# A change to a kernel

A Trainium2 kernel in Tile. Each change is traced through the code before it is run; then its result is given, and at the end why.

## The inputs

From the reference program:

~~~python
D_MODEL = 2048
BATCH = 1
SEQ = 256
DEPTH = 1
N_META = 16
POOL_WIDTH = D_MODEL
POOL_WINDOWS = (2, 4, 8, 16)
N_POOL_GROUPS = len(POOL_WINDOWS)
POOL_GROUP = POOL_WIDTH // N_POOL_GROUPS
CONV_WIDTH = D_MODEL
CONV_K = 3
N_BRANCHES = 2
FFN_HIDDEN = ((8 * D_MODEL // 3 + 255) // 256) * 256
IN_PROJ_WIDTH = POOL_WIDTH + 3 * CONV_WIDTH + N_BRANCHES * D_MODEL
EPS = 1e-6
kernel_name = "hybrid_pool_shortconv_gated_block"
_drawn_inputs = setup_inputs
def setup_inputs(seed: int = 0) -> dict:
    key = jax.random.key(seed)
    ks = jax.random.split(key, 16)
    f32 = jnp.float32
    nrm = lambda k, shape, scale: jax.random.normal(k, shape, f32) * scale
    return {
        "x": nrm(ks[0], (BATCH, SEQ, D_MODEL), 1.0),
        "meta_tokens": nrm(ks[1], (N_META, D_MODEL), 1.0),
        "norm_mix_g": 1.0 + nrm(ks[2], (D_MODEL,), 0.02),
        "w_in": nrm(ks[3], (D_MODEL, IN_PROJ_WIDTH), D_MODEL ** -0.5),
        "b_gate": nrm(ks[4], (N_BRANCHES * D_MODEL,), 0.02),
        "pool_w": nrm(ks[5], (N_POOL_GROUPS, POOL_GROUP, POOL_GROUP), POOL_GROUP ** -0.5),
        "pool_scale": 1.0 + nrm(ks[6], (POOL_WIDTH,), 0.02),
        "conv_w": nrm(ks[7], (CONV_K, CONV_WIDTH), CONV_K ** -0.5),
        "conv_out_w": nrm(ks[8], (CONV_WIDTH, D_MODEL), CONV_WIDTH ** -0.5),
        "w_o": nrm(ks[9], (D_MODEL, D_MODEL), D_MODEL ** -0.5),
        "norm_ffn_g": 1.0 + nrm(ks[10], (D_MODEL,), 0.02),
        "w_gate_up": nrm(ks[11], (D_MODEL, 2 * FFN_HIDDEN), D_MODEL ** -0.5),
        "w_down": nrm(ks[12], (FFN_HIDDEN, D_MODEL), FFN_HIDDEN ** -0.5),
        "norm_final_g": 1.0 + nrm(ks[13], (D_MODEL,), 0.02),
    }
def setup_inputs(seed=0):
    import zlib
    import numpy as np
    out = dict(_drawn_inputs(seed))
    spreads = {}
    factors = {'norm_mix_g': 2.862,
     'b_gate': 8.0,
     'pool_scale': 26.689,
     'norm_ffn_g': 14.405,
     'norm_final_g': 7.683}
    for name, (base, spread) in spreads.items():
        noise = np.random.default_rng([zlib.crc32(name.encode()), seed]).standard_normal(out[name].shape)
        drawn = base * np.exp(spread * noise) if base else spread * noise
        out[name] = __import__('jax').numpy.asarray(drawn.astype(out[name].dtype))
    for name, factor in factors.items():
        out[name] = (out[name] * factor).astype(out[name].dtype)
    return out
~~~

## The kernel

This version passes the check below.

~~~python
from contextlib import ExitStack
import concourse.bass as bass
import concourse.tile as tile
from concourse import mybir
from concourse._compat import with_exitstack
from concourse.masks import make_identity
F32 = mybir.dt.float32
F32R = mybir.dt.float32r
AF = mybir.ActivationFunctionType
ALU = mybir.AluOpType
PSUM = bass.MemoryType.PSUM
P = 128
D = 2048
KT = D // P
NMETA = 16
SEQ = 256
T = NMETA + SEQ
HALO = 2
NH = SEQ + HALO
WINDOWS = (2, 4, 8, 16)
GT = KT // len(WINDOWS)
FF = 5632
FT = FF // P
EPS = 1e-6
CH = 8
HEAD = CH // 2
LOADS_AHEAD = 4
SPLITS_AHEAD = 2
BW = 4
BC = BW * P
NC = D // BC
NB = SEQ // P
FC = FF // BC
C_GMIX, C_CONV, C_GFFN = 0, 16, 64
NCONST = 80
CPAD = 96
SPAD = 34
TPAD = 320
T0 = TPAD - T
@with_exitstack
def block_kernel(ctx: ExitStack, tc: tile.TileContext, xT, xn, gfin, consts, spread, weights, out):
    nc = tc.nc
    one = ctx.enter_context(tc.tile_pool(name="one", bufs=1))
    apool = ctx.enter_context(tc.tile_pool(name="apool", bufs=1))
    wraw = ctx.enter_context(tc.tile_pool(name="wraw", bufs=5))
    whi = ctx.enter_context(tc.tile_pool(name="whi", bufs=3))
    wlo = ctx.enter_context(tc.tile_pool(name="wlo", bufs=3))
    ps = ctx.enter_context(tc.tile_pool(name="ps", bufs=8, space=PSUM))
    scope = ExitStack()
    spool = scope.enter_context(tc.tile_pool(name="spool", bufs=KT))
    early = ExitStack()
    tmp = early.enter_context(tc.tile_pool(name="tmp", bufs=1))
    cst = one.tile([P, CPAD], F32, name="cst")
    xall = one.tile([P, KT, T], F32, name="xall", tag="stream")
    ones = one.tile([P, P], F32, name="ones")
    ident = one.tile([P, P], F32, name="ident")
    nc.scalar.dma_start(out=cst[:, :NCONST], in_=consts)
    nc.vector.memset(ones, 1.0)
    def col(base, j):
        return cst[:, base + j : base + j + 1]
    def bank():
        return ps.tile([P, 512], F32, name="acc")
    def ring(name, n=SEQ):
        return tmp.tile([P, n], F32, name=name, tag="ring", bufs=10)
    def keep(name, slot):
        return tmp.tile([P, NH], F32, name=name, tag=f"keep{slot}")
    dummy = bank()
    for _ in range(WARM):
        nc.tensor.matmul(out=dummy[:, :P], lhsT=ones, rhs=ones, start=True, stop=True)
    make_identity(nc, ident)
    raws, splits = {}, {}
    n_chunks = weights.shape[0]
    def load(c, eng=None, parts=1):
        raw = wraw.tile([P, CH * P], F32, name="raw")
        step = CH * P // parts
        for s in range(0, CH * P, step):
            (eng or nc.sync).dma_start(out=raw[:, s : s + step], in_=weights[c, :, s : s + step])
        raws[c] = raw
    def split_weights(c, parts=1):
        raw = raws.pop(c)
        hi = whi.tile([P, CH * P], F32R, name="hi")
        lo = wlo.tile([P, CH * P], F32R, name="lo")
        step = CH * P // parts
        for s in range(0, CH * P, step):
            q = slice(s, s + step)
            nc.scalar.copy(out=hi[:, q], in_=raw[:, q])
            nc.vector.tensor_tensor(out=lo[:, q], in0=raw[:, q], in1=hi[:, q], op=ALU.subtract)
        splits[c] = hi, lo
    state = {"tile": 0, "loaded": 0, "split": 0}
    def advance(c):
        while state["loaded"] < min(c + LOADS_AHEAD + 1, n_chunks):
            load(state["loaded"])
            state["loaded"] += 1
        while state["split"] < min(c + SPLITS_AHEAD + 1, n_chunks):
            split_weights(state["split"])
            state["split"] += 1
    def next_tile():
        c, i = divmod(state["tile"], CH)
        if i == 0:
            advance(c)
            splits.pop(c - 1, None)
        state["tile"] += 1
        hi, lo = splits[c]
        return hi[:, i * P : (i + 1) * P], lo[:, i * P : (i + 1) * P]
    def next_block():
        c, i = divmod(state["tile"], CH)
        assert i % BW == 0
        if i == 0:
            advance(c)
            splits.pop(c - 1, None)
        state["tile"] += BW
        hi, lo = splits[c]
        return hi[:, i * P : (i + BW) * P], lo[:, i * P : (i + BW) * P]
    def mm_rows(p, a, b, block, first, last):
        hi, lo = block
        t = slice(a.shape[-1] - SEQ + b * P, a.shape[-1] - SEQ + (b + 1) * P)
        nc.tensor.matmul(out=p, lhsT=a[:, 0, t], rhs=hi, start=first, stop=False)
        nc.tensor.matmul(out=p, lhsT=a[:, 0, t], rhs=lo, start=False, stop=False)
        nc.tensor.matmul(out=p, lhsT=a[:, 1, t], rhs=hi, start=False, stop=last)
    def rows(acts, held=0, n=None, before=None):
        ps_ = [bank() for _ in range(NB)]
        n = n or len(acts)
        for k in range(n - held):
            if before and k == n - BW:
                before()
            blk = next_block()
            for b in range(NB):
                mm_rows(ps_[b], acts[k], b, blk, k == 0, k == n - 1)
        kept = []
        for k in range(n - held, n):
            kept.append(next_block())
            mm_rows(ps_[0], acts[k], 0, kept[-1], k == 0, k == n - 1)
        for k, blk in zip(range(n - held, n), kept):
            mm_rows(ps_[1], acts[k], 1, blk, k == 0, k == n - 1)
        return ps_
    def mm_pair(p, a, off, first, last):
        hi, lo = next_tile()
        nc.tensor.matmul(out=p, lhsT=hi, rhs=a[:, :, off : off + SEQ], start=first, stop=False)
        nc.tensor.matmul(out=p[:, :SEQ], lhsT=lo, rhs=a[:, 0, off : off + SEQ], start=False, stop=last)
    def mm_flat(p, a, off, n, first, last):
        hi, lo = next_tile()
        p = p[:, :n]
        nc.tensor.matmul(out=p, lhsT=hi, rhs=a[:, 0, off : off + n], start=first, stop=False)
        nc.tensor.matmul(out=p, lhsT=hi, rhs=a[:, 1, off : off + n], start=False, stop=False)
        nc.tensor.matmul(out=p, lhsT=lo, rhs=a[:, 0, off : off + n], start=False, stop=last)
    def pair(rhs, off=0):
        p = bank()
        for i, a in enumerate(rhs):
            mm_pair(p, a, off, i == 0, i == len(rhs) - 1)
        return p
    def flat(rhs, off, n):
        p = bank()
        for i, a in enumerate(rhs):
            mm_flat(p, a, off, n, i == 0, i == len(rhs) - 1)
        return p
    def join(p):
        b = ring("b")
        nc.scalar.copy(out=b, in_=p[:, SEQ : 2 * SEQ])
        t = ring("t")
        nc.vector.tensor_tensor(out=t, in0=p[:, :SEQ], in1=b, op=ALU.add)
        return t
    def binary(o, a, b, op=ALU.mult):
        nc.vector.tensor_tensor(out=o, in0=a, in1=b, op=op)
        return o
    def split(dst, src, scale=None):
        n = src.shape[-1]
        hi, lo = dst[:, 0, :n], dst[:, 1, :n]
        if scale is None:
            nc.scalar.copy(out=hi, in_=src)
            nc.vector.tensor_tensor(out=lo, in0=src, in1=hi, op=ALU.subtract)
        else:
            nc.scalar.activation(out=hi, in_=src, func=AF.Copy, scale=scale)
            nc.vector.scalar_tensor_tensor(out=lo, in0=src, scalar=scale, in1=hi, op0=ALU.mult, op1=ALU.subtract)
        return dst[:, :, :n]
    def wide(src, scale):
        return split(spool.tile([P, 2, TPAD], F32R, name="xp")[:, :, T0:], src, scale)
    slots = {"a": 20, "b": 16, "x": 8}
    def slot(tag, shape, dt=F32):
        return apool.tile(shape, dt, name="act", tag=tag, bufs=slots[tag])
    def narrow(src, tag):
        return split(slot(tag, [P, 2, SEQ], F32R), src)
    def turn(src, c, make):
        for j in range(0, BW, 2):
            p = bank()
            for i in range(2):
                for b in range(NB):
                    q = i * SEQ + b * P
                    f = slice((j + i) * P, (j + i + 1) * P)
                    nc.tensor.transpose(out=p[:, q : q + P], in_=src[b][:, f], identity=ident)
            for i in range(2):
                make(c * BW + j + i, p[:, i * SEQ : (i + 1) * SEQ])
    def add_square(acc, src, first):
        if first:
            nc.scalar.activation(out=acc, in_=src, func=AF.Square)
            return
        sq = ring("sq", src.shape[-1])
        nc.scalar.activation(out=sq, in_=src, func=AF.Square)
        binary(acc, acc, sq, ALU.add)
    def rsqrt(r, ms, sd, y, y2, m2):
        nc.scalar.activation(out=sd, in_=ms, func=AF.Sqrt)
        nc.vector.reciprocal(out=y, in_=sd)
        nc.vector.tensor_tensor(out=y2, in0=y, in1=y, op=ALU.mult)
        nc.vector.scalar_tensor_tensor(out=m2, in0=ms, scalar=-0.5, in1=y2, op0=ALU.mult, op1=ALU.mult)
        nc.vector.scalar_tensor_tensor(out=r, in0=m2, scalar=1.5, in1=y, op0=ALU.add, op1=ALU.mult)
    def mean(o, p):
        nc.vector.tensor_scalar(out=o, in0=p, scalar1=1.0 / D, scalar2=EPS, op0=ALU.mult, op1=ALU.add)
    def rstd(acc, n, name):
        tot = bank()
        nc.tensor.matmul(out=tot[:, :n], lhsT=ones, rhs=acc, start=True, stop=True)
        ms = ring("ms", n)
        mean(ms, tot[:, :n])
        r = one.tile([P, n], F32, name=name)
        rsqrt(r, ms, ring("sd", n), ring("y", n), ring("y2", n), ring("m2", n))
        return r
    def square_sum(n, name):
        return one.tile([P, n], F32, name=name, tag="ssq")
    xsp = []
    heads = [bank() for _ in range(HEAD)]
    w0 = WINDOWS[0]
    for c in range(KT * HEAD // CH):
        k0 = c * CH // HEAD
        k1 = k0 + CH // HEAD
        parts = 2 if c == 0 else 1
        if c == 0:
            for k in range(k0, k1):
                nc.sync.dma_start(out=xall[:, k : k + 1, :], in_=xT[:, k : k + 1, :])
        else:
            nc.sync.dma_start(out=xall[:, k0:k1, :], in_=xT[:, k0:k1, :])
        load(c, nc.scalar if c == 0 else None, parts)
        state["loaded"] = c + 1
    for c in range(KT * HEAD // CH):
        k0 = c * CH // HEAD
        k1 = k0 + CH // HEAD
        xsp += [wide(xall[:, k, :], col(C_GMIX, k)) for k in range(k0, k1)]
        split_weights(c, 2 if c == 0 else 1)
        state["split"] = c + 1
        for k in range(k0, k1):
            for m in range(HEAD):
                cc, i = divmod(state["tile"], CH)
                state["tile"] += 1
                hi, lo = splits[cc]
                hi, lo = hi[:, i * P : (i + 1) * P], lo[:, i * P : (i + 1) * P]
                p, a, f, last = heads[m][:, : SEQ + w0], xsp[k], NMETA - w0, k == KT - 1
                nc.tensor.matmul(out=p, lhsT=hi, rhs=a[:, 0, f:], start=k == 0, stop=False)
                nc.tensor.matmul(out=p, lhsT=hi, rhs=a[:, 1, f:], start=False, stop=False)
                nc.tensor.matmul(out=p, lhsT=lo, rhs=a[:, 0, f:], start=False, stop=last)
    acc1 = square_sum(T, "acc1")
    for k in range(KT):
        add_square(acc1, xall[:, k, :], k == 0)
    pooled = []
    def pool(j, p, r):
        w = WINDOWS[j // GT]
        n = SEQ + w
        u = binary(ring("u", n), p[:, :n], r[:, T - n :])
        s, lo, d = u, 0, 1
        while d < w:
            nxt = ring("win", n)
            nc.vector.tensor_tensor(out=nxt[:, lo + d :], in0=s[:, lo + d :], in1=s[:, lo : n - d], op=ALU.add)
            s, lo, d = nxt, lo + d, 2 * d
        pl = ring("pl")
        nc.vector.scalar_tensor_tensor(out=pl, in0=s[:, w:], scalar=1.0 / w, in1=u[:, w:],
                                       op0=ALU.mult, op1=ALU.subtract)
        pooled.append(narrow(pl, "a"))
    w = WINDOWS[HEAD // GT]
    p = flat(xsp, NMETA - w, SEQ + w)
    r1 = rstd(acc1, T, "r1")
    for j in range(HEAD):
        pool(j, heads[j], r1)
    pool(HEAD, p, r1)
    for j in range(HEAD + 1, KT):
        w = WINDOWS[j // GT]
        pool(j, flat(xsp, NMETA - w, SEQ + w), r1)
    rh, rs = r1[:, T - NH :], r1[:, NMETA:]
    zs = []
    for j in range(KT):
        gc = binary(keep("gc", 0), flat(xsp, NMETA - HALO, NH)[:, :NH], rh)
        v = binary(ring("v", NH), flat(xsp, NMETA - HALO, NH)[:, :NH], rh)
        q = binary(ring("q", NH), gc, v)
        y = ring("c0")
        nc.scalar.activation(out=y, in_=q[:, :SEQ], func=AF.Copy, scale=col(C_CONV, j))
        for i in (1, 2):
            o = ring("c1") if i == 1 else keep("cv", 1)[:, :SEQ]
            nc.vector.scalar_tensor_tensor(out=o, in0=q[:, i : i + SEQ], scalar=col(C_CONV + i * KT, j), in1=y,
                                           op0=ALU.mult, op1=ALU.add)
            y = o
        g = binary(ring("g"), join(pair(xsp, NMETA)), rs)
        zs.append(narrow(binary(ring("z"), g, y), "b"))
    r1p = one.tile([P, NB], F32, name="r1p")
    p = bank()
    for b in range(NB):
        t = slice(NMETA + b * P, NMETA + (b + 1) * P)
        nc.tensor.transpose(out=p[:, b * P : (b + 1) * P], in_=r1[:, t], identity=ident)
    for b in range(NB):
        nc.vector.tensor_copy(out=r1p[:, b : b + 1], in_=p[:, b * P : b * P + 1])
    early.close()
    tmr = scope.enter_context(tc.tile_pool(name="tmr", bufs=1))
    ss, s_rows = [], {}
    def turn_s(c):
        turn(s_rows.pop(c), c, lambda j, p: ss.append(narrow(p, "a")))
    def gates(bias):
        gs = []
        for b, p in enumerate(rows(xsp)):
            g = slot("x", [P, BC])
            nc.vector.scalar_tensor_tensor(out=g, in0=p, scalar=r1p[:, b : b + 1], in1=bias, op0=ALU.mult, op1=ALU.add)
            nc.scalar.activation(out=g, in_=g, func=AF.Sigmoid)
            gs.append(g)
        return gs
    for c in range(NC):
        sp = tmr.tile([P, 3, BC], F32, name="sp", tag="sp", bufs=2)
        nc.gpsimd.dma_start(out=sp, in_=spread[:, :, c * BC : (c + 1) * BC])
        ga = gates(sp[:, 0, :])
        for g in ga:
            binary(g, g, sp[:, 2, :])
        if c > 0:
            turn_s(c - 1)
        gb = gates(sp[:, 1, :])
        for b, p in enumerate(rows(pooled[c * GT : (c + 1) * GT])):
            binary(ga[b], p, ga[b])
        for b, p in enumerate(rows(zs)):
            binary(gb[b], p, gb[b])
            binary(gb[b], gb[b], ga[b], ALU.add)
        s_rows[c] = gb
    scope.close()
    hpool = scope.enter_context(tc.tile_pool(name="hpool", bufs=KT))
    tmr = scope.enter_context(tc.tile_pool(name="tmr", bufs=1))
    hn = one.tile([P, NB, D], F32, name="hn", tag="stream")
    nc.gpsimd.dma_start(out=hn, in_=xn)
    sq2 = one.tile([P, NB, NC], F32, name="sq2")
    r2 = one.tile([P, NB], F32, name="r2")
    hsp = []
    def turn_h(c):
        turn([hn[:, b, c * BC : (c + 1) * BC] for b in range(NB)], c,
             lambda j, p: hsp.append(split(hpool.tile([P, 2, SEQ], F32R, name="hp"), p, col(C_GFFN, j))))
    for c in range(NC):
        for b, p in enumerate(rows(ss, n=KT, before=(lambda: turn_s(NC - 1)) if c == 0 else None)):
            h = hn[:, b, c * BC : (c + 1) * BC]
            binary(h, p, h, ALU.add)
            junk = tmr.tile([P, BC], F32, name="junk", tag="row", bufs=4)
            nc.scalar.activation(out=junk, in_=h, func=AF.Square, accum_out=sq2[:, b, c : c + 1])
        if c > 0:
            turn_h(c - 1)
    st2 = one.tile([P, NB, SPAD], F32, name="st2")
    for b in range(NB):
        ms, sd, y, y2, m2 = [st2[:, b, i : i + 1] for i in range(5)]
        binary(ms, sq2[:, b, 0:1], sq2[:, b, 1:2], ALU.add)
        binary(ms, ms, sq2[:, b, 2:3], ALU.add)
        binary(ms, ms, sq2[:, b, 3:4], ALU.add)
        mean(ms, ms)
        rsqrt(r2[:, b : b + 1], ms, sd, y, y2, m2)
    acts, a_rows = [], {}
    def turn_a(c):
        order = [t for t in slots for _ in range(slots[t])]
        turn(a_rows.pop(c), c, lambda j, p: acts.append(narrow(p, order[j])))
    for c in range(FC):
        gs = []
        for b, p in enumerate(rows(hsp, n=KT, before=(lambda: turn_h(NC - 1)) if c == 0 else None)):
            r = r2[:, b : b + 1]
            g = tmr.tile([P, BC], F32, name="gs", tag="row", bufs=4)
            nc.scalar.activation(out=g, in_=p, func=AF.Sigmoid, scale=r)
            nc.vector.scalar_tensor_tensor(out=g, in0=p, scalar=r, in1=g, op0=ALU.mult, op1=ALU.mult)
            gs.append(g)
        if c > 0:
            turn_a(c - 1)
        for b, p in enumerate(rows(hsp)):
            nc.vector.scalar_tensor_tensor(out=gs[b], in0=p, scalar=r2[:, b : b + 1], in1=gs[b], op0=ALU.mult, op1=ALU.mult)
        a_rows[c] = gs
    first = rows(acts, n=FT, before=lambda: turn_a(FC - 1))
    scope.close()
    fin = ctx.enter_context(tc.tile_pool(name="fin", bufs=1))
    gf = fin.tile([P, D], F32, name="gf")
    nc.gpsimd.dma_start(out=gf, in_=gfin)
    hg = fin.tile([P, NB, D], F32, name="hg")
    junk = fin.tile([P, BC], F32, name="junk")
    part = fin.tile([P, NB, NC], F32, name="part")
    base = fin.tile([P, NB], F32, name="base")
    st = fin.tile([P, NB, 6], F32, name="st")
    preload = fin.tile([P, 1], F32, name="preload")
    for c in range(NC):
        q = slice(c * BC, (c + 1) * BC)
        last = c == NC - 1
        for b, p in enumerate(first if c == 0 else rows(acts, HELD if last else 0)):
            h = hn[:, b, q]
            binary(h, p, h, ALU.add)
            nc.scalar.activation(out=junk, in_=h, func=AF.Square, accum_out=part[:, b, c : c + 1])
            (nc.vector if last else nc.gpsimd).tensor_tensor(out=hg[:, b, q], in0=h, in1=gf[:, q], op=ALU.mult)
            if c == 0 and b == 1:
                nc.scalar.activation(out=preload, in_=ones[:, 0:1], func=AF.Sqrt)
            if c == NC - 2:
                s = base[:, b : b + 1]
                binary(s, part[:, b, 0:1], part[:, b, 1:2], ALU.add)
                binary(s, s, part[:, b, 2:3], ALU.add)
                mean(s, s)
            if last:
                ms, sd, y, y2, m2, r = [st[:, b, i : i + 1] for i in range(6)]
                nc.vector.scalar_tensor_tensor(out=ms, in0=part[:, b, c : c + 1], scalar=1.0 / D, in1=base[:, b : b + 1],
                                               op0=ALU.mult, op1=ALU.add)
                rsqrt(r, ms, sd, y, y2, m2)
                o, half = hg[:, b, :], D // 2
                nc.vector.tensor_scalar(out=o[:, :half], in0=o[:, :half], scalar1=r, scalar2=None, op0=ALU.mult)
                nc.sync.dma_start(out=out[b * P : (b + 1) * P, :half], in_=o[:, :half])
                nc.scalar.activation(out=o[:, half:], in_=o[:, half:], func=AF.Copy, scale=r)
                nc.scalar.dma_start(out=out[b * P : (b + 1) * P, half:], in_=o[:, half:])
HELD = 6
WARM = 12
def tiles_of(w):
    import numpy as np
    k, m = w.shape
    return np.asarray(w).reshape(k // P, P, m // P, P).transpose(2, 0, 1, 3)
def by_rows(t):
    m, k = t.shape[:2]
    return t.reshape(m // BW, BW, k, P, P).transpose(0, 2, 1, 3, 4)
def stream_of(w_in, pool_w, conv_out_w, w_o, w_gate_up, w_down):
    import numpy as np
    wi = tiles_of(w_in)
    wp = np.concatenate([tiles_of(g) for g in np.asarray(pool_w)])
    wc, wo, wg, wd = (tiles_of(w) for w in (conv_out_w, w_o, w_gate_up, w_down))
    rows = [wi[:HEAD].transpose(1, 0, 2, 3)] + [wi[j] for j in range(HEAD, KT)]
    for j in range(KT):
        rows += [wi[2 * KT + j], wi[3 * KT + j], wi[KT + j]]
    for c in range(NC):
        j, k = c * BW, (c + 1) * BW
        rows += [by_rows(w[j:k]) for w in (wi[4 * KT : 5 * KT], wi[5 * KT :], wp, wc)]
    rows += [by_rows(wo)]
    for c in range(FC):
        j, k = c * BW, (c + 1) * BW
        rows += [by_rows(wg[j:k]), by_rows(wg[FT + j : FT + k])]
    rows += [by_rows(wd)]
    total = sum(r.size for r in rows) // (P * P)
    out = np.empty((total // CH, P, CH, P), wi.dtype)
    flat, i = out.transpose(0, 2, 1, 3), 0
    for r in rows:
        for t in r.reshape(-1, P, P):
            flat[i // CH, i % CH] = t
            i += 1
    return out.reshape(total // CH, P, CH * P)
def kernel(x, meta_tokens, norm_mix_g, w_in, b_gate, pool_w, pool_scale, conv_w, conv_out_w, w_o,
           norm_ffn_g, w_gate_up, w_down, norm_final_g):
    import numpy as np
    import concourse.bacc as bacc
    from concourse.bass_utils import run_bass_kernel_spmd
    def cols(v):
        return np.asarray(v).reshape(-1, P).T
    seq = np.concatenate([np.asarray(meta_tokens), np.asarray(x)[0]], axis=0)
    arrays = {
        "xT": np.ascontiguousarray(seq.reshape(T, KT, P).transpose(2, 1, 0)),
        "xn": np.ascontiguousarray(np.asarray(x)[0].reshape(NB, P, D).transpose(1, 0, 2)),
        "gfin": np.ascontiguousarray(np.broadcast_to(np.asarray(norm_final_g), (P, D))),
        "consts": np.ascontiguousarray(np.concatenate(
            [cols(v) for v in (norm_mix_g, conv_w, norm_ffn_g)], axis=1)),
        "spread": np.ascontiguousarray(np.broadcast_to(
            np.concatenate([np.asarray(b_gate), np.asarray(pool_scale)]).reshape(1, 3, D), (P, 3, D))),
        "weights": stream_of(w_in, pool_w, conv_out_w, w_o, w_gate_up, w_down),
    }
    nc = bacc.Bacc("TRN2", target_bir_lowering=False, num_devices=1)
    args = [nc.dram_tensor(n, v.shape, mybir.dt.from_np(v.dtype), kind="ExternalInput").ap()
            for n, v in arrays.items()]
    args.append(nc.dram_tensor("out", (SEQ, D), F32, kind="ExternalOutput").ap())
    with tile.TileContext(nc) as tc:
        block_kernel(tc, *args)
    r = run_bass_kernel_spmd(nc, [arrays], core_ids=[0])
    return r.results[0]["out"].reshape(1, SEQ, D)
~~~

## The check

Each version is built for the chip and then run in the instruction-level simulator with its race detector on. The run must end, and the outputs must be finite and agree with the reference within bounds. A version can fail by a data race, a semaphore race, a deadlock, NaN or inf, wrong values, a read of memory that it has not written, or a refusal by the build. The simulator fills memory that was never written with NaN and refuses most reads of bytes that still belong to an earlier tile. Tile gives a tile its slot at its first write; tiles of one tag take their slots in the order in which the code first writes them, while other ready work may be reordered; a deadlock over slots is found when the kernel is built.

## Change 1, to the kernel above

~~~diff
--- before.py
+++ after.py
@@ -24,8 +24,8 @@
 EPS = 1e-6
 CH = 8
 HEAD = CH // 2
-LOADS_AHEAD = 4
-SPLITS_AHEAD = 2
+RAWS = 5
+RING = 3
 BW = 4
 BC = BW * P
 NC = D // BC
@@ -42,11 +42,12 @@
     nc = tc.nc
     one = ctx.enter_context(tc.tile_pool(name="one", bufs=1))
     apool = ctx.enter_context(tc.tile_pool(name="apool", bufs=1))
-    wraw = ctx.enter_context(tc.tile_pool(name="wraw", bufs=5))
-    whi = ctx.enter_context(tc.tile_pool(name="whi", bufs=3))
-    wlo = ctx.enter_context(tc.tile_pool(name="wlo", bufs=3))
-    ps = ctx.enter_context(tc.tile_pool(name="ps", bufs=8, space=PSUM))
+    wraw = ctx.enter_context(tc.tile_pool(name="wraw", bufs=RAWS))
+    whi = ctx.enter_context(tc.tile_pool(name="whi", bufs=RING))
+    wlo = ctx.enter_context(tc.tile_pool(name="wlo", bufs=RING))
+    ps = ctx.enter_context(tc.tile_pool(name="ps", bufs=4, space=PSUM))
     scope = ExitStack()
+    bpool = scope.enter_context(tc.tile_pool(name="bpool", bufs=KT))
     spool = scope.enter_context(tc.tile_pool(name="spool", bufs=KT))
     early = ExitStack()
     tmp = early.enter_context(tc.tile_pool(name="tmp", bufs=1))
@@ -58,8 +59,12 @@
     nc.vector.memset(ones, 1.0)
     def col(base, j):
         return cst[:, base + j : base + j + 1]
-    def bank():
-        return ps.tile([P, 512], F32, name="acc")
+    state = {"tile": 0, "loaded": 0, "cut": 0, "ready": 0, "bank": 0}
+    def bank(tag=None):
+        if tag is None:
+            tag = "qc"[state["bank"] % 2]
+            state["bank"] += 1
+        return ps.tile([P, 512], F32, name="acc", tag=tag, bufs=4)
     def ring(name, n=SEQ):
         return tmp.tile([P, n], F32, name=name, tag="ring", bufs=10)
     def keep(name, slot):
@@ -68,7 +73,7 @@
     for _ in range(WARM):
         nc.tensor.matmul(out=dummy[:, :P], lhsT=ones, rhs=ones, start=True, stop=True)
     make_identity(nc, ident)
-    raws, splits = {}, {}
+    raws = {}
     n_chunks = weights.shape[0]
     def load(c, eng=None, parts=1):
         raw = wraw.tile([P, CH * P], F32, name="raw")
@@ -76,29 +81,62 @@
         for s in range(0, CH * P, step):
             (eng or nc.sync).dma_start(out=raw[:, s : s + step], in_=weights[c, :, s : s + step])
         raws[c] = raw
-    def split_weights(c, parts=1):
-        raw = raws.pop(c)
-        hi = whi.tile([P, CH * P], F32R, name="hi")
-        lo = wlo.tile([P, CH * P], F32R, name="lo")
-        step = CH * P // parts
-        for s in range(0, CH * P, step):
-            q = slice(s, s + step)
-            nc.scalar.copy(out=hi[:, q], in_=raw[:, q])
-            nc.vector.tensor_tensor(out=lo[:, q], in0=raw[:, q], in1=hi[:, q], op=ALU.subtract)
-        splits[c] = hi, lo
-    state = {"tile": 0, "loaded": 0, "split": 0}
-    def advance(c):
-        while state["loaded"] < min(c + LOADS_AHEAD + 1, n_chunks):
-            load(state["loaded"])
-            state["loaded"] += 1
-        while state["split"] < min(c + SPLITS_AHEAD + 1, n_chunks):
-            split_weights(state["split"])
-            state["split"] += 1
+    jobs, held_tiles, splits = job_list(n_chunks), [], {}
+    homes = [(whi, wlo)]
+    def part(j):
+        used = [sum(1 for _, h in held_tiles if h == i) for i in range(len(homes))]
+        i = used.index(min(used))
+        assert used[i] < RING
+        held_tiles.append((j, i))
+        return (homes[i][0].tile([P, CH * P], F32R, name="hi"), homes[i][1].tile([P, CH * P], F32R, name="lo"))
+    def cut(hi, lo, raw):
+        nc.scalar.copy(out=hi, in_=raw)
+        nc.vector.tensor_tensor(out=lo, in0=raw, in1=hi, op=ALU.subtract)
+    def split_weights(j, parts=1):
+        kind, c = jobs[j]
+        if kind == 1:
+            raw = raws.pop(c)
+            hi, lo = part(j)
+            step = CH * P // parts
+            for s in range(0, CH * P, step):
+                q = slice(s, s + step)
+                cut(hi[:, q], lo[:, q], raw[:, q])
+            splits[j] = hi, lo
+        else:
+            r0, r1_ = raws.pop(c), raws.pop(c + 1)
+            b12, b11, b22, b21 = r0[:, :BC], r0[:, BC:], r1_[:, :BC], r1_[:, BC:]
+            ta = sums.tile([P, 2 * BC], F32, name="ta")
+            td = sums.tile([P, 2 * BC], F32, name="td")
+            (ah, al), (bh, bl), (ch, cl), (dh, dl) = [part(j) for _ in range(4)]
+            nc.vector.tensor_tensor(out=ta[:, :BC], in0=b11, in1=b12, op=ALU.add)
+            cut(bh[:, :BC], bl[:, :BC], b11)
+            nc.vector.tensor_tensor(out=ta[:, BC:], in0=b12, in1=b22, op=ALU.add)
+            nc.vector.tensor_tensor(out=td[:, :BC], in0=ta[:, :BC], in1=b22, op=ALU.add)
+            nc.vector.tensor_tensor(out=td[:, BC:], in0=td[:, :BC], in1=b21, op=ALU.add)
+            cut(ah, al, ta)
+            cut(dh, dl, td)
+            cut(ch, cl, r1_)
+            splits[j] = {"b11": (bh[:, :BC], bl[:, :BC]),
+                         "t1": (ah[:, :BC], al[:, :BC]), "t3": (ah[:, BC:], al[:, BC:]),
+                         "t2": (dh[:, :BC], dl[:, :BC]), "t4": (dh[:, BC:], dl[:, BC:]),
+                         "b22": (ch[:, :BC], cl[:, :BC]), "b21": (ch[:, BC:], cl[:, BC:])}
+        state["ready"] = j + 1
+        state["cut"] = c + (1 if kind == 1 else 2)
+    def advance(j):
+        held_tiles[:] = [h for h in held_tiles if h[0] >= j]
+        splits.pop(j - 1, None)
+        while True:
+            while state["loaded"] < min(state["cut"] + RAWS, n_chunks):
+                load(state["loaded"])
+                state["loaded"] += 1
+            r = state["ready"]
+            if r == len(jobs) or len(held_tiles) + jobs[r][0] > RING * len(homes):
+                return
+            split_weights(r)
     def next_tile():
         c, i = divmod(state["tile"], CH)
         if i == 0:
             advance(c)
-            splits.pop(c - 1, None)
         state["tile"] += 1
         hi, lo = splits[c]
         return hi[:, i * P : (i + 1) * P], lo[:, i * P : (i + 1) * P]
@@ -107,7 +145,6 @@
         assert i % BW == 0
         if i == 0:
             advance(c)
-            splits.pop(c - 1, None)
         state["tile"] += BW
         hi, lo = splits[c]
         return hi[:, i * P : (i + BW) * P], lo[:, i * P : (i + BW) * P]
@@ -174,21 +211,44 @@
         return dst[:, :, :n]
     def wide(src, scale):
         return split(spool.tile([P, 2, TPAD], F32R, name="xp")[:, :, T0:], src, scale)
-    slots = {"a": 20, "b": 16, "x": 8}
+    slots = {"a": 20, "x": 8}
     def slot(tag, shape, dt=F32):
+        if tag == "b":
+            return bpool.tile(shape, dt, name="zact")
         return apool.tile(shape, dt, name="act", tag=tag, bufs=slots[tag])
     def narrow(src, tag):
         return split(slot(tag, [P, 2, SEQ], F32R), src)
-    def turn(src, c, make):
+    def turn(src, make, tag=None):
         for j in range(0, BW, 2):
-            p = bank()
+            p = bank(tag)
             for i in range(2):
                 for b in range(NB):
                     q = i * SEQ + b * P
-                    f = slice((j + i) * P, (j + i + 1) * P)
-                    nc.tensor.transpose(out=p[:, q : q + P], in_=src[b][:, f], identity=ident)
-            for i in range(2):
-                make(c * BW + j + i, p[:, i * SEQ : (i + 1) * SEQ])
+                    nc.tensor.transpose(out=p[:, q : q + P], in_=src[b][:, (j + i) * P : (j + i + 1) * P], identity=ident)
+            make(j // 2, p)
+    def pair_forms(p, tile_of, strassen, g=(None, None)):
+        if not strassen:
+            t = [split(tile_of([P, 2, SEQ]), p[:, i * SEQ : (i + 1) * SEQ], g[i]) for i in range(2)]
+            return {f"a{b + 1}{i + 1}": (t[i][:, 0, b * P : (b + 1) * P], t[i][:, 1, b * P : (b + 1) * P])
+                    for i in range(2) for b in range(NB)}
+        f = tmr.tile([P, 8, P], F32, name="f", tag="f", bufs=1)
+        pv = p.rearrange("p (i b t) -> p i b t", i=2, b=NB)
+        for i, dst in enumerate((f[:, 0:8:7, :], f[:, 1:3, :])):
+            if g[i] is None:
+                nc.scalar.copy(out=dst, in_=pv[:, i])
+            else:
+                nc.scalar.activation(out=dst, in_=pv[:, i], func=AF.Copy, scale=g[i])
+        binary(f[:, 3], f[:, 7], f[:, 2], ALU.subtract)
+        binary(f[:, 5], f[:, 0], f[:, 7], ALU.subtract)
+        binary(f[:, 4], f[:, 3], f[:, 0], ALU.subtract)
+        binary(f[:, 6], f[:, 1], f[:, 4], ALU.add)
+        forms = {}
+        for h in range(2):
+            hi, lo = tile_of([P, 4, P]), tile_of([P, 4, P])
+            cut(hi, lo, f[:, 4 * h : 4 * h + 4, :])
+            for i in range(4):
+                forms[FORMS[4 * h + i]] = (hi[:, i, :], lo[:, i, :])
+        return forms
     def add_square(acc, src, first):
         if first:
             nc.scalar.activation(out=acc, in_=src, func=AF.Square)
@@ -232,8 +292,8 @@
         k0 = c * CH // HEAD
         k1 = k0 + CH // HEAD
         xsp += [wide(xall[:, k, :], col(C_GMIX, k)) for k in range(k0, k1)]
+        held_tiles.clear()
         split_weights(c, 2 if c == 0 else 1)
-        state["split"] = c + 1
         for k in range(k0, k1):
             for m in range(HEAD):
                 cc, i = divmod(state["tile"], CH)
@@ -296,7 +356,9 @@
     tmr = scope.enter_context(tc.tile_pool(name="tmr", bufs=1))
     ss, s_rows = [], {}
     def turn_s(c):
-        turn(s_rows.pop(c), c, lambda j, p: ss.append(narrow(p, "a")))
+        def make(m, p):
+            ss.extend(narrow(p[:, i * SEQ : (i + 1) * SEQ], "a") for i in range(2))
+        turn(s_rows.pop(c), make)
     def gates(bias):
         gs = []
         for b, p in enumerate(rows(xsp)):
@@ -321,78 +383,165 @@
             binary(gb[b], gb[b], ga[b], ALU.add)
         s_rows[c] = gb
     scope.close()
-    hpool = scope.enter_context(tc.tile_pool(name="hpool", bufs=KT))
+    homes.append(tuple(scope.enter_context(tc.tile_pool(name=n, bufs=RING)) for n in ("whi2", "wlo2")))
+    sums = scope.enter_context(tc.tile_pool(name="sums", bufs=1))
     tmr = scope.enter_context(tc.tile_pool(name="tmr", bufs=1))
+    after = ExitStack()
+    hpool = after.enter_context(tc.tile_pool(name="hpool", bufs=2 * KT // 2 + 2 * STRASSEN))
     hn = one.tile([P, NB, D], F32, name="hn", tag="stream")
     nc.gpsimd.dma_start(out=hn, in_=xn)
     sq2 = one.tile([P, NB, NC], F32, name="sq2")
-    r2 = one.tile([P, NB], F32, name="r2")
-    hsp = []
+    st2 = one.tile([P, NB, SPAD], F32, name="st2")
+    hf, h_rows = {}, {}
+    def h_rows_of(c):
+        h_rows[c] = []
+        for b in range(NB):
+            r = slot("x", [P, BC])
+            nc.scalar.activation(out=r, in_=hn[:, b, c * BC : (c + 1) * BC], func=AF.Copy, scale=st2[:, b, 1:2])
+            h_rows[c].append(r)
     def turn_h(c):
-        turn([hn[:, b, c * BC : (c + 1) * BC] for b in range(NB)], c,
-             lambda j, p: hsp.append(split(hpool.tile([P, 2, SEQ], F32R, name="hp"), p, col(C_GFFN, j))))
+        def make(m, p):
+            m += 2 * c
+            hf[m] = pair_forms(p, lambda shape: hpool.tile(shape, F32R, name="hp"), m < STRASSEN,
+                               [col(C_GFFN, 2 * m + i) for i in range(2)])
+        turn(h_rows.pop(c), make)
+    def early_turns():
+        for c in range(NC - 1):
+            h_rows_of(c)
+            turn_h(c)
     for c in range(NC):
-        for b, p in enumerate(rows(ss, n=KT, before=(lambda: turn_s(NC - 1)) if c == 0 else None)):
+        before = {0: lambda: turn_s(NC - 1), NC - 1: early_turns}.get(c)
+        for b, p in enumerate(rows(ss, n=KT, before=before)):
             h = hn[:, b, c * BC : (c + 1) * BC]
             binary(h, p, h, ALU.add)
-            junk = tmr.tile([P, BC], F32, name="junk", tag="row", bufs=4)
+            junk = tmr.tile([P, BC], F32, name="junk", tag="row", bufs=2)
             nc.scalar.activation(out=junk, in_=h, func=AF.Square, accum_out=sq2[:, b, c : c + 1])
-        if c > 0:
-            turn_h(c - 1)
-    st2 = one.tile([P, NB, SPAD], F32, name="st2")
+        if c == NC - 2:
+            for b in range(NB):
+                ms, s, sd = [st2[:, b, i : i + 1] for i in range(3)]
+                binary(ms, sq2[:, b, 0:1], sq2[:, b, 1:2], ALU.add)
+                binary(ms, ms, sq2[:, b, 2:3], ALU.add)
+                mean(sd, ms)
+                nc.scalar.activation(out=sd, in_=sd, func=AF.Sqrt)
+                nc.vector.reciprocal(out=s, in_=sd)
+    h_rows_of(NC - 1)
     for b in range(NB):
-        ms, sd, y, y2, m2 = [st2[:, b, i : i + 1] for i in range(5)]
-        binary(ms, sq2[:, b, 0:1], sq2[:, b, 1:2], ALU.add)
-        binary(ms, ms, sq2[:, b, 2:3], ALU.add)
+        ms, s, sd, rest, r, y, y2, m2, sq = [st2[:, b, i : i + 1] for i in range(9)]
         binary(ms, ms, sq2[:, b, 3:4], ALU.add)
         mean(ms, ms)
-        rsqrt(r2[:, b : b + 1], ms, sd, y, y2, m2)
-    acts, a_rows = [], {}
-    def turn_a(c):
-        order = [t for t in slots for _ in range(slots[t])]
-        turn(a_rows.pop(c), c, lambda j, p: acts.append(narrow(p, order[j])))
-    for c in range(FC):
-        gs = []
-        for b, p in enumerate(rows(hsp, n=KT, before=(lambda: turn_h(NC - 1)) if c == 0 else None)):
-            r = r2[:, b : b + 1]
-            g = tmr.tile([P, BC], F32, name="gs", tag="row", bufs=4)
-            nc.scalar.activation(out=g, in_=p, func=AF.Sigmoid, scale=r)
-            nc.vector.scalar_tensor_tensor(out=g, in0=p, scalar=r, in1=g, op0=ALU.mult, op1=ALU.mult)
-            gs.append(g)
-        if c > 0:
-            turn_a(c - 1)
-        for b, p in enumerate(rows(hsp)):
-            nc.vector.scalar_tensor_tensor(out=gs[b], in0=p, scalar=r2[:, b : b + 1], in1=gs[b], op0=ALU.mult, op1=ALU.mult)
-        a_rows[c] = gs
-    first = rows(acts, n=FT, before=lambda: turn_a(FC - 1))
-    scope.close()
-    fin = ctx.enter_context(tc.tile_pool(name="fin", bufs=1))
-    gf = fin.tile([P, D], F32, name="gf")
-    nc.gpsimd.dma_start(out=gf, in_=gfin)
-    hg = fin.tile([P, NB, D], F32, name="hg")
-    junk = fin.tile([P, BC], F32, name="junk")
-    part = fin.tile([P, NB, NC], F32, name="part")
-    base = fin.tile([P, NB], F32, name="base")
-    st = fin.tile([P, NB, 6], F32, name="st")
-    preload = fin.tile([P, 1], F32, name="preload")
-    for c in range(NC):
-        q = slice(c * BC, (c + 1) * BC)
-        last = c == NC - 1
-        for b, p in enumerate(first if c == 0 else rows(acts, HELD if last else 0)):
-            h = hn[:, b, q]
-            binary(h, p, h, ALU.add)
-            nc.scalar.activation(out=junk, in_=h, func=AF.Square, accum_out=part[:, b, c : c + 1])
-            (nc.vector if last else nc.gpsimd).tensor_tensor(out=hg[:, b, q], in0=h, in1=gf[:, q], op=ALU.mult)
-            if c == 0 and b == 1:
+        rsqrt(r, ms, sq, y, y2, m2)
+        binary(rest, s, sd)
+        nc.vector.tensor_scalar(out=rest, in0=rest, scalar1=-1.0, scalar2=2.0, op0=ALU.mult, op1=ALU.add)
+        binary(rest, rest, sd)
+        binary(rest, rest, r)
+    state["job"] = state["tile"] // CH
+    def take():
+        j = state["job"]
+        advance(j)
+        state["job"] += 1
+        return splits[j]
+    def mm3(p, a, w, first, last):
+        (ah, al), (wh, wl) = a, w
+        nc.tensor.matmul(out=p, lhsT=ah, rhs=wh, start=first, stop=False)
+        nc.tensor.matmul(out=p, lhsT=ah, rhs=wl, start=False, stop=False)
+        nc.tensor.matmul(out=p, lhsT=al, rhs=wh, start=False, stop=last)
+    def group(forms, plan, late, held=0):
+        plain = {k: bank("c") for k in ("11", "12", "21", "22")}
+        prods = {k: bank("q") for k in ("p1", "p5", "p6", "p7")}
+        banks = {**plain, **prods}
+        count = {k: 0 for k in banks}
+        n_s = sum(s for _, s in plan)
+        total = {k: n_s for k in prods}
+        total.update({k: 2 * (len(plan) - n_s) + (n_s if k != "22" else 0) for k in plain})
+        def add(key, a, w):
+            count[key] += 1
+            mm3(banks[key], a, w, count[key] == 1, count[key] == total[key])
+        def plain_step(f, k, w, keys):
+            for key in keys:
+                b, c = int(key[0]), int(key[1]) - 1
+                add(key, f[f"a{b}{k + 1}"], [x[:, c * BC : (c + 1) * BC] for x in w])
+        extra, kept = None, []
+        for i, (m, s) in enumerate(plan):
+            if m in late:
+                late.pop(m)()
+            if s:
+                w = take()
+                for key, a, b in UNIT:
+                    add(key, forms[m][a], w[b])
+            else:
+                for k in range(2):
+                    w = take()
+                    if i < len(plan) - held:
+                        plain_step(forms[m], k, w, ("11", "12", "21", "22"))
+                    else:
+                        kept.append((forms[m], k, w))
+            if s and all(not x for _, x in plan[i + 1 :]):
+                e = {k: slot("x", [P, BC]) for k in plain}
+                nc.scalar.copy(out=e["11"], in_=prods["p1"])
+                binary(e["12"], prods["p6"], e["11"], ALU.add)
+                binary(e["21"], prods["p7"], e["12"], ALU.add)
+                binary(e["12"], prods["p5"], e["12"], ALU.subtract)
+                binary(e["22"], prods["p5"], e["21"], ALU.subtract)
+                extra = e
+        return plain, extra, kept, plain_step
+    a_rows = {}
+    def turn_a(c, af, m0):
+        def make(m, p):
+            af[m0 + m] = pair_forms(p, lambda shape: slot(next(order), shape, F32R), m0 + m < STRASSEN)
+        order = af["order"]
+        turn(a_rows.pop(c), make, "q")
+    def gate_up(c, late):
+        plain, e, _, _ = group(hf, plan_of(KT // 2), late)
+        rest = [st2[:, b, 3:4] for b in range(NB)]
+        out_ = []
+        for b in range(NB):
+            g, u = e[f"{b + 1}1"], e[f"{b + 1}2"]
+            binary(g, plain[f"{b + 1}1"], g, ALU.add)
+            sg = tmr.tile([P, BC], F32, name="sg", tag="row", bufs=2)
+            nc.scalar.activation(out=sg, in_=g, func=AF.Sigmoid, scale=rest[b])
+            binary(u, plain[f"{b + 1}2"], u, ALU.add)
+            nc.vector.scalar_tensor_tensor(out=g, in0=g, scalar=rest[b], in1=sg, op0=ALU.mult, op1=ALU.mult)
+            nc.vector.scalar_tensor_tensor(out=g, in0=u, scalar=rest[b], in1=g, op0=ALU.mult, op1=ALU.mult)
+            out_.append(g)
+        a_rows[c] = out_
+    c = 0
+    tail = {}
+    for ci, n in enumerate(CHUNKS):
+        af = {"order": iter(["a"] * slots["a"])}
+        for i in range(n):
+            late = {}
+            if c == 0:
+                late[KT // 2 - 2] = lambda: turn_h(NC - 1)
+            elif i > 0:
+                late[KT // 2 - 3] = lambda c=c, i=i: turn_a(c - 1, af, 2 * (i - 1))
+            gate_up(c, late)
+            c += 1
+        last = ci == len(CHUNKS) - 1
+        if last:
+            after.close()
+            fin = scope.enter_context(tc.tile_pool(name="fin", bufs=1))
+            gf = fin.tile([P, D], F32, name="gf")
+            nc.gpsimd.dma_start(out=gf, in_=gfin)
+            hg = fin.tile([P, NB, D], F32, name="hg")
+            junk = fin.tile([P, BC], F32, name="junk")
+            sq = fin.tile([P, NB, NC], F32, name="sq")
+            st = fin.tile([P, NB, 7], F32, name="st")
+            preload = fin.tile([P, 1], F32, name="preload")
+        def finish(b, cb):
+            h, q = hn[:, b, cb * BC : (cb + 1) * BC], slice(cb * BC, (cb + 1) * BC)
+            nc.scalar.activation(out=junk, in_=h, func=AF.Square, accum_out=sq[:, b, cb : cb + 1])
+            nc.vector.tensor_tensor(out=hg[:, b, q], in0=h, in1=gf[:, q], op=ALU.mult)
+            base, ms, sd, y, y2, m2, r = [st[:, b, i : i + 1] for i in range(7)]
+            if cb == 0:
                 nc.scalar.activation(out=preload, in_=ones[:, 0:1], func=AF.Sqrt)
-            if c == NC - 2:
-                s = base[:, b : b + 1]
-                binary(s, part[:, b, 0:1], part[:, b, 1:2], ALU.add)
-                binary(s, s, part[:, b, 2:3], ALU.add)
-                mean(s, s)
-            if last:
-                ms, sd, y, y2, m2, r = [st[:, b, i : i + 1] for i in range(6)]
-                nc.vector.scalar_tensor_tensor(out=ms, in0=part[:, b, c : c + 1], scalar=1.0 / D, in1=base[:, b : b + 1],
+            elif cb == 1:
+                binary(base, sq[:, b, 0:1], sq[:, b, 1:2], ALU.add)
+                mean(base, base)
+            elif cb < NC - 1:
+                nc.vector.scalar_tensor_tensor(out=base, in0=sq[:, b, cb : cb + 1], scalar=1.0 / D, in1=base,
+                                               op0=ALU.mult, op1=ALU.add)
+            else:
+                nc.vector.scalar_tensor_tensor(out=ms, in0=sq[:, b, cb : cb + 1], scalar=1.0 / D, in1=base,
                                                op0=ALU.mult, op1=ALU.add)
                 rsqrt(r, ms, sd, y, y2, m2)
                 o, half = hg[:, b, :], D // 2
@@ -400,12 +549,58 @@
                 nc.sync.dma_start(out=out[b * P : (b + 1) * P, :half], in_=o[:, :half])
                 nc.scalar.activation(out=o[:, half:], in_=o[:, half:], func=AF.Copy, scale=r)
                 nc.scalar.dma_start(out=out[b * P : (b + 1) * P, half:], in_=o[:, half:])
-HELD = 6
+        for g in range(NC // 2):
+            late = {2 * n - 2: lambda: turn_a(c - 1, af, 2 * (n - 1))} if g == 0 else {}
+            ends = last and g == NC // 2 - 1
+            plain, e, kept, step = group(af, plan_of(2 * n), late, HELD if ends else 0)
+            keys = [f"{b + 1}{i + 1}" for b in range(NB) for i in range(2)]
+            for key in keys:
+                b, cb = int(key[0]) - 1, 2 * g + int(key[1]) - 1
+                h = hn[:, b, cb * BC : (cb + 1) * BC]
+                binary(h, h, e[key], ALU.add)
+            for key in keys:
+                b, cb = int(key[0]) - 1, 2 * g + int(key[1]) - 1
+                h = hn[:, b, cb * BC : (cb + 1) * BC]
+                for f, k, w in kept:
+                    step(f, k, w, (key,))
+                binary(h, plain[key], h, ALU.add)
+                if last:
+                    finish(b, cb)
+    scope.close()
+HELD = 2
+STRASSEN = 2
+CHUNKS = (4, 4, 3)
+FORMS = ("a11", "a12", "a22", "s1", "s2", "s3", "s4", "a21")
+UNIT = (("p1", "a11", "b11"), ("p5", "s1", "t1"), ("p6", "s2", "t2"), ("p7", "s3", "t3"),
+        ("11", "a12", "b21"), ("12", "s4", "b22"), ("21", "a22", "t4"))
 WARM = 12
 def tiles_of(w):
     import numpy as np
     k, m = w.shape
     return np.asarray(w).reshape(k // P, P, m // P, P).transpose(2, 0, 1, 3)
+def plan_of(n):
+    plain = list(range(STRASSEN, n))
+    plan = []
+    for m in range(STRASSEN):
+        plan.append((m, True))
+        plan += [(plain.pop(0), False) for _ in range(2)]
+    return plan + [(m, False) for m in plain]
+def groups():
+    c = 0
+    for n in CHUNKS:
+        for i in range(n):
+            yield True, c + i, KT // 2, 0
+        for g in range(NC // 2):
+            yield False, c, 2 * n, g
+        c += n
+def job_list(n_chunks):
+    tail = [s for _, _, n, _ in groups() for _, s in plan_of(n)]
+    c = n_chunks - 2 * len(tail)
+    jobs = [(1, i) for i in range(c)]
+    for s in tail:
+        jobs += [(4, c)] if s else [(1, c), (1, c + 1)]
+        c += 2
+    return jobs
 def by_rows(t):
     m, k = t.shape[:2]
     return t.reshape(m // BW, BW, k, P, P).transpose(0, 2, 1, 3, 4)
@@ -421,10 +616,15 @@
         j, k = c * BW, (c + 1) * BW
         rows += [by_rows(w[j:k]) for w in (wi[4 * KT : 5 * KT], wi[5 * KT :], wp, wc)]
     rows += [by_rows(wo)]
-    for c in range(FC):
-        j, k = c * BW, (c + 1) * BW
-        rows += [by_rows(wg[j:k]), by_rows(wg[FT + j : FT + k])]
-    rows += [by_rows(wd)]
+    for up, c, n, g in groups():
+        if up:
+            w, k0, c1, c2 = wg, 0, c * BW, FT + c * BW
+        else:
+            w, k0, c1, c2 = wd, c * BW, 2 * g * BW, (2 * g + 1) * BW
+        for m, s in plan_of(n):
+            for k in (k0 + 2 * m, k0 + 2 * m + 1):
+                blocks = [w[c1 : c1 + BW, k], w[c2 : c2 + BW, k]]
+                rows += blocks[::-1] if s else blocks
     total = sum(r.size for r in rows) // (P * P)
     out = np.empty((total // CH, P, CH, P), wi.dtype)
     flat, i = out.transpose(0, 2, 1, 3), 0
~~~

### Trace

1. The diff in order.
 - Constants: `RAWS = 5`, `RING = 3` replace the look-ahead constants.
 - Pools: `ps` becomes `bufs=4`; `bpool` (KT slots) takes tag "b" out of `apool`.
 - `bank(tag=None)`: tags "q" and "c", four slots each, alternating when no tag is given.
 - Weights: `job_list`, `part`, `cut`, `split_weights(j)`, `advance(j)`; kind 4 jobs cut two chunks into four hi/lo pairs, with `ta`, `td` in `sums`.
 - `turn(src, make, tag=None)`, `pair_forms`: activation forms, tile `f`.
 - Head loop: `held_tiles.clear()`. `turn_s` is adapted.
 - After `scope.close()`: second home, `sums`, `tmr`, `after`/`hpool` (20 slots).
 - `h_rows_of`, `turn_h`, `early_turns`, an early scale in `st2`, `rest`.
 - `take`, `mm3`, `group`, `turn_a`, `gate_up`, the chunk loop, `finish`.
 - Host: `plan_of`, `groups`, new stream order.

2. Does the Winograd algebra hold? `FORMS` places a11, a12, a22, s1, s2, s3, s4, a21 at f 0..7. `f[:, 0:8:7, :]` receives a11 and a21, `f[:, 1:3, :]` a12 and a22. Then s1 = a21-a22, s3 = a11-a21, s2 = s1-a11, s4 = a12+s2. Weights: t1 = b11+b12, t3 = b12+b22, t2 = t1+b22, t4 = t2+b21.
 - C11 = p1 + a12·b21, right.
 - C12 = p5-p6-p1 + s4·b22. p5-p6-p1 = a11·b12 + a11·b22 - (a21-a22)·b22; adding s4·b22 leaves a11·b12 + a12·b22, right.
 - e21 = p7+p6+p1 = a21·b11 - a22·t2; adding a22·t4 gives a21·b11 + a22·b21, right.
 - C22 = p5-p7-p6-p1 = a21·b12 + a22·b22, right.
 The sign choice is consistent, so wrong values do not come from here.

3. Does the stream match? For a Strassen entry `blocks[::-1]` puts column block 2 first: r0 = [b12 | b11], r1_ = [b22 | b21]. The code reads `b12, b11, b22, b21 = r0[:, :BC], r0[:, BC:], r1_[:, :BC], r1_[:, BC:]`. That matches. Plain chunks are [c1 | c2], read by `x[:, c * BC : (c + 1) * BC]`. Each plan entry covers two chunks, so `n_chunks - 2 * len(tail)` is the first tail chunk, and it equals `state["tile"] // CH` since every earlier section is a multiple of 8 tiles.

4. Can the weight ring starve? With one home, `len(held_tiles) + 4 > 3` stops a kind 4 job, so `sums` is not touched before it exists. With two homes the limit is 6; a kind 4 job with 2 held tiles fills 3 and 3. A needed job always fits, because `advance` first drops entries below j. Raw tiles: loads reach `cut + 5`, five slots, and a kind 4 job takes two. At the last group the four kept jobs total 4 tiles of 6 and nothing follows them. Closed.

5. Space in the third phase, per partition: `one` about 21.3 KB, `apool` 20×2048 + 8×2048 = 57344, `wraw` 20480, four split rings 49152, `sums` 8192, `tmr` 4096 + 4096, `hpool` 40960. The sum is about 205,700 bytes against about 212,800 (the Trainium skill's SBUF page gives about 208 KiB usable). The margin is about 7 KiB. In the early phases the "b" slots only move between pools, so their total is unchanged. PSUM: two tags of four one-bank slots, eight banks. `hpool` tiles: 2 Strassen pairs × 4 + 6 plain × 2 = 20, equal to its slots. Fits.

6. Tag "a": `ss` takes 16, then a chunk of four takes 8 + 12 = 20, and its first write comes after the last `rows(ss)` in the code. Tag "x": `gate_up` holds two rows of the previous block plus four `e` tiles, six of eight. Closed by `slots = {"a": 20, "x": 8}`.

7. PSUM slots before the tail. `rows` holds two banks, one of each tag. `early_turns` draws six more by alternation, three per tag, while at most one live accumulator per tag occupies a slot. Those turned banks are read by scalar copies and released, so they go round. No block there.

8. PSUM slots inside `group`. `plain = {k: bank("c") ...}` needs four "c" tiles, `prods` four "q" tiles: every bank. `plan_of(8)` is 0S, 2, 3, 1S, 4, 5, 6, 7. Entry 0S first-writes all four prods and also "11", "12", "21"; entry 2 first-writes "22". So after the second entry all four "c" slots belong to `plain`. They are last read in `gate_up`, at `binary(g, plain[...], g, ALU.add)` and `binary(u, plain[...], u, ALU.add)`, after the whole plan.

9. What turns run inside? Later calls use `turn(a_rows.pop(c), make, "q")`. At m = 5 (or 2n-2 in the down groups) the prods have been read out into `e` after 1S, so "q" slots come free. That call is safe.

10. The first `gate_up` is different: `late[KT // 2 - 2] = lambda: turn_h(NC - 1)`, run at m = 6. `turn_h` ends with `turn(h_rows.pop(c), make)`, without a tag. `turn` runs j = 0 and j = 2, so `bank(None)` is called twice, and `tag = "qc"[state["bank"] % 2]` gives one "q" and one "c" whatever the parity. Is a "c" slot free? By step 8, none: four live accumulators hold all four `bufs=4` slots.

11. Could one accumulator be released first? The transpose into the fifth "c" tile needs a slot, so it must wait for the last reader of a `plain` tile. That reader needs the complete sum. By `count[key] == total[key]`, with 12 plain steps left to count per key, the sum includes entries 6 and 7. Entry 6 reads `hf[6]`, entry 7 reads `hf[7]`; these come from the two turned banks, and one of the two is the "c" tile. For either parity the cycle is: transpose waits for `plain` release, release waits for its reader, the reader waits for the matmuls of m = 6 or 7, which wait for the copies of that transpose.

12. Can reordering help? Slots of one tag go in the order in which the code first writes them, and the turned tile is written fifth, after the four `plain` tiles. Even an earlier claim would break that order. The "q" tile alone would be fine, as the prods are drained after 1S, but the "c" one is not. `late.pop(m)()` is certain to run here, since `c == 0` in the first trip of the first chunk.

13. Remaining places. In pair forms, the strided copies read one PSUM operand; `binary(e["12"], prods["p6"], e["11"], ...)` has one PSUM input, within the VectorE limit of one. `st2` columns 1 and 2 are written at c = 2 before `early_turns` reads column 1 at c = 3. `rest` = s·... corrects the early scale: s·sd is approximately 1, so 2 - s·sd refines sd, times r. `finish` writes `base` before its later reads. `after.close()` precedes `fin`, in stack order.

14. Weighing: the arithmetic, stream, ring and space close. The one fault is the untagged `turn` in `turn_h(NC - 1)` inside a group that owns all four "c" banks; it holds on every schedule and shows when slots are assigned at build. The forecast is a deadlock over PSUM slots.

Verdict before the run: it deadlocks (chance of passing: 5 in 100).

### Result

The version deadlocked.

~~~text
DeadlockException: Deadlock detected!
Tile hi_7629 (needed by I-7639, InstTensorCopy from kernel.py::93) is waiting for a slot of tag 'hi' (without tag= or offset=, a tile's tag is its name) of pool 'whi2' (bufs=3); all of that tag's slots are held by hi_7509, hi_7527, hi_7545.
Tile acc_7575 (needed by I-7576, InstMatmult from kernel.py::227) is waiting for a slot of tag 'c' of pool 'ps' (bufs=4); all of that tag's slots are held by acc_7328, acc_7329, acc_7330, acc_7331.
Tile hi_7724 (needed by I-7726, InstTensorCopy from kernel.py::93) is waiting for a slot of tag 'hi' (without tag= or offset=, a tile's tag is its name) of pool 'whi' (bufs=3); all of that tag's slots are held by hi_7503, hi_7623, hi_7627.
Tile raw_7663 (needed by I-7664, InstDMACopy from kernel.py::82) is waiting for a slot of tag 'raw' (without tag= or offset=, a tile's tag is its name) of pool 'wraw' (bufs=5); all of that tag's slots are held by raw_7513, raw_7531, raw_7549, raw_7643, raw_7645.
If the tiles on a line above must be live at the same time, raise bufs= for their tag or give some of them another tag.
  line 658, in kernel: with tile.TileContext(nc) as tc:
~~~

## Trying a fix

Steps 10 and 11 found this fault. The message's `acc_7575` is the turned tile that drew tag 'c' in `turn_h(NC - 1)`; `acc_7328` to `acc_7331` are the four `plain` accumulators. The repair can turn through "q", drained after entry 1S.

~~~diff
--- before.py
+++ after.py
@@ -405,5 +405,5 @@
             hf[m] = pair_forms(p, lambda shape: hpool.tile(shape, F32R, name="hp"), m < STRASSEN,
                                [col(C_GFFN, 2 * m + i) for i in range(2)])
-        turn(h_rows.pop(c), make)
+        turn(h_rows.pop(c), make, "q")
     def early_turns():
         for c in range(NC - 1):
~~~

At m = 6 all four `prods` have been read into `e`, so both turned tiles find "q" slots and no fifth "c" tile arises. In `early_turns` six tiles pass through "q" beside one live accumulator of `rows`, leaving three slots. Six of eight "x" slots are used, and SBUF space is unchanged. The later code had never been scheduled, so a fault in the down groups or the final phase is the remaining risk. Chance of passing: 88 in 100.

The patched version passed the check.

The run confirms that turning through "q" lets the build order all instructions, and that the later phases pass too; the patched version was not run on a chip. The patch cures the fault. It gives up the alternation in `early_turns`: those six turned tiles no longer draw three "c" slots, but all pass through "q", beside the live accumulator there.

## Why change 1 failed

The deciding rule comes from the way slots are handed out: when every slot of a tag is taken, the next tile of that tag waits until the last use of one of the tiles in those slots is over. So work that these tiles need before their last use cannot itself draw from that tag while they hold all its slots. With a slot free it can. Before the change, `ps` was one set of eight slots, `rows` held two of them, and the turns found the rest free.

On a chip. The build stops while the instructions are being ordered, so no program exists and nothing reaches a chip.

The trace in hindsight. Two details of the trace are wrong. Step 7 says that the turned banks are read by scalar copies; the four entries m = 2 to 5 go through `split`, whose `nc.vector.scalar_tensor_tensor` reads the bank as well. Step 11 speaks of 12 plain steps left per key; 12 is the whole plan's count, and at m = 6 four are left, those of entries 6 and 7. Steps 8 and 10 decide the case, and step 11 closes the cycle. Step 9's finding that `turn_a` with "q" is safe is borne out by the patched version, which also gives `turn_h` that tag. Its pass settles the checks of steps 2 to 6 as far as the simulator goes; for step 7 it tested "q" alone in `early_turns`, not the alternation.

To carry over. When PSUM banks are divided into tags and one block holds every slot of a tag until its end, check the tag of each bank drawn by work called from inside that block, default arguments and alternation included.
